# A change to a kernel

A Trainium2 kernel in Tile. Each change is traced through the code before it is run; then its result is given, and at the end why.

## The inputs

From the reference program:

~~~python
D_MODEL = 1024
BATCH = 1
SEQ = 512
DEPTH = 1
GRID_W = 64
CTX_LEN = 256
D_MIX = D_MODEL
HEAD_DIM = 64
D_NA = D_MIX // 2
D_RW = D_MIX - D_NA
H_NA = D_NA // HEAD_DIM
H_RW = D_RW // HEAD_DIM
NA_KH = 8
NA_KW = 16
NA_CB = 16
NA_CBW = 2 * NA_CB
RW_LORA_W = 64
RW_LORA_A = 64
RW_LORA_G = 128
N_DIR = 2
D_RW_IN = 3 * D_RW + N_DIR * (RW_LORA_W + RW_LORA_A) + RW_LORA_G
D_IN = 3 * D_NA + D_RW_IN
MOE_GROUPS = 4
MOE_PER_GROUP = 8
N_EXPERTS = MOE_GROUPS * MOE_PER_GROUP
MOE_TOPK = 2
D_EXPERT = 512
ROPE_THETA = 10000.0
NORM_EPS = 1e-6
RW_LN_EPS = 64e-5
NEG = -1e30
kernel_name = 'hymba_natten_rwkv7_hmoe_dit_block'
_drawn_inputs = setup_inputs
def setup_inputs(seed: int = 0) -> dict:
    key = jax.random.key(seed)
    ks = iter(jax.random.split(key, 40))
    f32 = jnp.float32
    nrm = lambda shape, s: jax.random.normal(next(ks), shape, f32) * s
    L, D = DEPTH, D_MODEL
    w0_base = jnp.tile(-6.0 + 5.0 * jnp.linspace(0.0, 1.0, HEAD_DIM, dtype=f32) ** 0.9, H_RW)
    return {
        'x': nrm((BATCH, SEQ, D), 1.0),
        'c': nrm((BATCH, D), 1.0),
        'ctx': nrm((BATCH, CTX_LEN, D), 1.0),
        'c_ctx': nrm((D,), 1.0),
        'w_mod': nrm((L, D, 6 * D), 0.5 * D ** -0.5),
        'b_mod': nrm((L, 6 * D), 0.02),
        'norm1_g': 1.0 + nrm((L, D), 0.02),
        'norm2_g': 1.0 + nrm((L, D), 0.02),
        'w_in': nrm((L, D, D_IN), D ** -0.5),
        'na_q_g': 1.0 + nrm((L, HEAD_DIM), 0.02),
        'na_k_g': 1.0 + nrm((L, HEAD_DIM), 0.02),
        'na_rpb': nrm((L, H_NA, 2 * NA_KH - 1, 2 * NA_KW - 1), 0.2),
        'rw_mu_prev': 0.5 * jax.random.uniform(next(ks), (L, D_RW_IN), f32),
        'rw_mu_next': 0.5 * jax.random.uniform(next(ks), (L, D_RW_IN), f32),
        'rw_w0': w0_base + nrm((L, N_DIR, D_RW), 0.1),
        'rw_w_up': nrm((L, N_DIR, RW_LORA_W, D_RW), 0.1),
        'rw_a0': nrm((L, N_DIR, D_RW), 0.1),
        'rw_a_up': nrm((L, N_DIR, RW_LORA_A, D_RW), RW_LORA_A ** -0.5),
        'rw_g_up': nrm((L, RW_LORA_G, D_RW), RW_LORA_G ** -0.5),
        'rw_k_k': 0.85 + nrm((L, D_RW), 0.02),
        'rw_k_a': 1.0 + nrm((L, D_RW), 0.02),
        'rw_r_k': nrm((L, H_RW, HEAD_DIM), 0.1),
        'rw_ln_g': 1.0 + nrm((L, D_RW), 0.02),
        'rw_ln_b': nrm((L, D_RW), 0.02),
        'w_out': nrm((L, D_MIX, D), D_MIX ** -0.5),
        'moe_wg': nrm((L, D, MOE_GROUPS), D ** -0.5),
        'moe_bg': nrm((L, MOE_GROUPS), 0.01),
        'moe_we': nrm((L, MOE_GROUPS, D, MOE_PER_GROUP), D ** -0.5),
        'moe_be': nrm((L, MOE_GROUPS, MOE_PER_GROUP), 0.01),
        'moe_w1': nrm((L, N_EXPERTS, D, D_EXPERT), D ** -0.5),
        'moe_w3': nrm((L, N_EXPERTS, D, D_EXPERT), D ** -0.5),
        'moe_w2': nrm((L, N_EXPERTS, D_EXPERT, D), D_EXPERT ** -0.5),
    }
def setup_inputs(seed=0):
    import zlib
    import numpy as np
    out = dict(_drawn_inputs(seed))
    spreads = {}
    factors = {'b_mod': 2.728,
     'norm1_g': 7.693,
     'norm2_g': 12.977,
     'na_q_g': 8.0,
     'na_k_g': 22.587,
     'na_rpb': 21.734,
     'rw_w_up': 4.942,
     'rw_a0': 8.0,
     'rw_k_k': 200.0,
     'rw_k_a': 200.0,
     'rw_ln_g': 200.0,
     'rw_ln_b': 200.0,
     'moe_bg': 33.839,
     'moe_be': 38.545}
    for name, (base, spread) in spreads.items():
        noise = np.random.default_rng([zlib.crc32(name.encode()), seed]).standard_normal(out[name].shape)
        drawn = base * np.exp(spread * noise) if base else spread * noise
        out[name] = __import__('jax').numpy.asarray(drawn.astype(out[name].dtype))
    for name, factor in factors.items():
        out[name] = (out[name] * factor).astype(out[name].dtype)
    return out
~~~

## The kernel

This version passes the check below. Parts that the changes do not touch are left out, as marked.

~~~python
import numpy as np
from contextlib import ExitStack
import concourse.bass as bass
import concourse.tile as tile
from concourse import mybir
from concourse._compat import with_exitstack
F32 = mybir.dt.float32
F32R = mybir.dt.float32r
I32 = mybir.dt.int32
BF16 = mybir.dt.bfloat16
AF = mybir.ActivationFunctionType
ALU = mybir.AluOpType
# ... lines 13 to 16 left out
KT = 8
SEQ = 512
CTX = 256
TOK = SEQ + CTX
# ... lines 21 to 50 left out
def rope_pack():
# ... lines 52 to 57 left out
    for ax in range(2):
        for hf in range(2):
            out[0, ax, hf] = cos[:, ax].T
# ... lines 61 to 66 stand in the diff
    cs = np.clip(np.arange(64) - 8, 0, 48)
# ... lines 68 to 74 stand in the diff
        dr = np.broadcast_to(kr[None] - qr[:, None] + 7, ok.shape)
        dc = np.clip(kc[None] - qc[:, None], -15, 15) + 15
# ... lines 77 to 87 left out
def layout(i):
# ... lines 89 to 106 left out
    rk = np.asarray(i['rw_r_k'][0])
# ... lines 108 to 130 left out
    o['w1'] = np.asarray(i['moe_w1'][0])
# ... lines 132 to 144 stand in the diff
        s.dbg = dbg or {}
        s.strict, s.filler, s.early, s.PO, s.fin = False, None, False, None, {}
# ... lines 147 to 149 left out
    def mm(s, out, l, r, start=True, stop=True):
        i = s.nc.tensor.matmul(out, l, r, start=start, stop=stop)
        return s.tc.keep_in_program_order(i) if s.strict else i
# ... lines 153 to 162 left out
    def ps(s, shape=(128, 512), tag='g', name='pg'):
        pool, bufs = s.banks[tag]
        return pool.tile(list(shape), F32, name=name, tag=tag, bufs=bufs)
    def psum_pool(s, name, **tags):
        es = ExitStack()
        pool = es.enter_context(s.tc.tile_pool(name=name, bufs=1, space=PSUM, reuse_waits="tile"))
        for t, n in tags.items():
            s.banks[t] = (pool, n)
        return es
    def act(s, out, in_, f=AF.Copy, **k):
        return s.nc.scalar.activation(out, in_, f, **k)
# ... lines 174 to 177 left out
        for _ in range(3):
# ... lines 179 to 181 left out
    def split_mm(s, out, lh, ll, rh, rl, start, stop):
        s.mm(out, lh, rh, start, False)
        s.mm(out, lh, rl, False, False)
        s.mm(out, ll, rh, False, stop)
    def run(s):
        tc, nc, ctx = s.tc, s.nc, s.ctx
        L = s.L = ctx.enter_context(tc.tile_pool(name="keep", bufs=1, side="left"))
# ... lines 189 to 200 left out
        s.VD = dt([768, 512], F32, name="VDd")
# ... lines 202 to 206 left out
        s.gs = L.tile([128, 512], F32, name="gs")
        s.modv = L.tile([128, 16], F32, name="modv")
        s.gate = dt([2, 1024], F32, name="gated")
        s.small_params()
        A = ExitStack()
        s.PA = A.enter_context(tc.tile_pool(name="pa", bufs=1, side="left", reuse_waits="tile"))
        s.hth = [s.PA.tile([128, TOK], F32R, name=f"hth{k}") for k in range(KT)]
        s.htl = [s.PA.tile([128, TOK], F32R, name=f"htl{k}") for k in range(KT)]
        psa = s.psum_pool("psa", pr=3, sv=1)
        s.norm1()
# ... lines 217 to 225 stand in the diff
        nc.vector.tensor_tensor(s.mu0, prm[:, P_MU:P_MU + 15], prm[:, P_MU + 15:P_MU + 30], ALU.add)
        nc.vector.tensor_scalar(s.mu0, s.mu0, -1.0, 1.0, op0=ALU.mult, op1=ALU.add)
        s.qg = L.tile([128, 1], F32, name="qg")
        nc.vector.tensor_scalar(s.qg, prm[:, P_QG:P_QG + 1], 0.125, None, op0=ALU.mult)
        s.a0h = L.tile([128, 12], F32, name="a0h")
# ... lines 231 to 236 left out
        s.act(t, cc, AF.Tanh, scale=0.5)
        nc.vector.tensor_scalar(t, t, 0.5, 0.5, op0=ALU.mult, op1=ALU.add)
        nc.vector.tensor_tensor(s.scc[:, :, 0:2], t.rearrange("p (k m) -> p k m", m=2), cc.rearrange("p (k m) -> p k m", m=2), ALU.mult)
    def norm1(s):
        tc, nc = s.tc, s.nc
        with tc.tile_pool(name="p0", bufs=1, side="right", reuse_waits="tile") as P0:
            xs = []
            for i in range(6):
                xt = P0.tile([128, 1024], F32, name="xt", bufs=6)
# ... lines 246 to 274 left out
        pm = s.ps(tag='rm' if j % 2 else 'sv', name="pm")
        for kt in range(KT):
# ... lines 277 to 283 left out
        pc = s.ps((128, 8), tag='nt', name="pc")
# ... lines 285 to 294 left out
        pl, pcx = s.ps(tag='pr', name="ptl"), s.ps((128, 256), tag='ip', name="ptc")
# ... lines 296 to 300 left out
        hs = P0.tile([128, TOK], F32, name="hs", bufs=2)
# ... lines 302 to 309 left out
        hs = []
# ... lines 311 to 322 left out
            pt = s.ps((128, b - a), tag='ip', name="ip")
# ... lines 324 to 336 left out
        for pt, a, b in s.in_tile(nm):
# ... lines 338 to 341 left out
    def rwkv_prep(s):
        tc, nc, L, PA = s.tc, s.nc, s.L, s.PA
        with tc.tile_pool(name="pb", bufs=1, side="right", reuse_waits="tile") as PB:
# ... lines 345 to 349 left out
            for d in range(2):
# ... lines 351 to 353 left out
                s.th.append(t)
# ... lines 355 to 358 left out
            nc.gpsimd.memset(s.ND[:, 24:32, :], 0.0)
# ... lines 360 to 367 stand in the diff
                if p < 3:
# ... lines 369 to 381 left out
    def transposed(s, src, tag, name, tag2=None):
        p0, p1 = s.ps(tag=tag, name=name + "0"), s.ps((128, 256), tag=tag2 or tag, name=name + "1")
# ... lines 384 to 386 left out
    def rw_pair(s, p):
# ... lines 388 to 393 left out
        s.act(sq, k, AF.Square, scale=kkc)
        pn = s.ps((128, 12), tag='pr', name="pnk")
# ... lines 396 to 400 left out
        rex = PB.tile([128, 6, 128], F32, name="sq", bufs=2)
        s.act(rex.rearrange("p i (h f) -> p (i h) f", f=64), sn[:, 0:12, None].to_broadcast([128, 12, 64]))
        p0, p1 = s.transposed(rex.rearrange("p a b -> p (a b)"), 'pr', "pr")
# ... lines 404 to 415 left out
        p0, p1 = s.transposed(v, 'pr', "pv")
        s.act(vt[:, 0:4].rearrange("p a b -> p (a b)"), p0)
# ... lines 418 to 424 stand in the diff
        nc.vector.tensor_copy(s.bonus[:, :, 2 * p:2 * p + 2], pb.rearrange("p (a b) -> p a b", b=2))
        s.solve(p, NO)
    def rw_dir(s, p, d, k, r, kk, NO):
# ... lines 428 to 436 left out
        for hf in range(2):
            tk, c0 = slice(384 * hf, 384 * hf + 384), 6 * hf
            pq = s.ps((128, 384), tag='pr', name="psg")
# ... lines 440 to 445 left out
            pa = s.ps((128, 384), tag='pr', name="paf")
# ... lines 447 to 449 left out
            pe = s.ps((128, 390), tag='pr', name="pce")
# ... lines 451 to 485 left out
    def solve(s, p, NO):
# ... lines 487 to 489 left out
        T = PB.tile([128, 32, 32], F32, name="Tc")
# ... lines 491 to 567 left out
    def na_square(s, g, pts):
        PA = s.PA
        gain = s.prm[:, P_KG:P_KG + 1] if g == 'k' else s.qg
        nr = PA.tile([128, TOK], F32, name="nr", bufs=2)
        sq = PA.tile([128, TOK], F32, name="nx", bufs=2)
        for pt, a, b in pts:
# ... lines 574 to 580 left out
        nr, sq = t
        pn = s.ps((128, 12), tag='nt', name="pnn")
# ... lines 583 to 589 left out
    def na_norm(s, g, p, t):
        nc = s.nc
        nr, rex = t
        if g == 'k':
            p0, p1 = s.transposed(rex, 'nt', "pnt", 'rm')
            nc.vector.tensor_tensor(nr[:, 0:512], nr[:, 0:512], p0, ALU.mult)
            nc.vector.tensor_tensor(nr[:, 512:768], nr[:, 512:768], p1, ALU.mult)
            nc.sync.dma_start(s.KTd[p], nr)
            return 0.65
# ... lines 599 to 608 stand in the diff
            s.act(nr[:, a:b], pt)
        return nr
    def na_store(s, p, nr):
        nc, PA = s.nc, s.PA
        p0, p1 = s.transposed(nr, 'nt', "pnv", 'rm')
# ... lines 614 to 618 left out
    def na_qk(s, g, p):
# ... lines 620 to 624 left out
        nr = PA.tile([128, TOK], F32, name="nr", bufs=2)
        sq = PA.tile([128, TOK], F32, name="nx", bufs=2)
        for pt, a, b in pts:
            s.act(nr[:, a:b], pt, AF.Copy, scale=gain)
            s.act(sq[:, a:b], pt, AF.Square)
        pn = s.ps((128, 12), tag='nt', name="pnn")
# ... lines 631 to 636 left out
        rex = PA.tile([128, TOK], F32, name="nx", bufs=2)
        s.act(rex[:, 0:n].rearrange("p (b f) -> p b f", f=64), st[:, 0:nb, None].to_broadcast([128, nb, 64]))
        if g == 'k':
            p0, p1 = s.transposed(rex, 'nt', "pnt")
            nc.vector.tensor_tensor(nr[:, 0:512], nr[:, 0:512], p0, ALU.mult)
            nc.vector.tensor_tensor(nr[:, 512:768], nr[:, 512:768], p1, ALU.mult)
            nc.sync.dma_start(s.KTd[p], nr)
        else:
            p0 = s.ps(tag='nt', name="pnt0")
# ... lines 646 to 653 stand in the diff
        nr = PA.tile([128, TOK], F32, name="nr", bufs=2)
        for pt, a, b in s.in_tile(f'nv{p}'):
            s.act(nr[:, a:b], pt)
        p0, p1 = s.transposed(nr, 'nt', "pnv")
        vt = PA.tile([128, 6, 128], F32, name="nx", bufs=2)
        s.act(vt[:, 0:4].rearrange("p a b -> p (a b)"), p0)
        s.act(vt[:, 4:6].rearrange("p a b -> p (a b)"), p1)
        nc.sync.dma_start(s.NV[:, 128 * p:128 * p + 128].rearrange("(i t) f -> t i f", t=128), vt)
    def rest_mods(s, q):
        nc, PA = s.nc, s.PA
        wsrc = s.A['w_mod'].rearrange("(k p) n -> p k n", p=128)
        for j in range(2):
            c0 = 2048 + 1024 * q + 512 * j
            pm = s.ps(tag='rm', name="pm")
# ... lines 668 to 677 left out
                pc = s.ps((128, 4), tag='rm', name="pc")
# ... lines 679 to 683 left out
            else:
                row = PA.tile([1, 512], F32, name="nr", bufs=2)
                nc.sync.dma_start(row, s.A['b_mod'][2 + q, 512 * j:512 * j + 512][None])
                pr = s.ps((1, 512), tag='rm', name="pgt")
                s.mm(pr, s.cst[:, C_SEL:C_SEL + 1], mr)
                nc.vector.tensor_tensor(row, row, pr, ALU.add)
                nc.sync.dma_start(s.gate[q // 3:q // 3 + 1, 512 * j:512 * j + 512], row)
# ... lines 691 to 697 stand in the diff
        s.TTz = [PC.tile([128, 2, 4, 2, 64], F32, name=f"TTz{b}") for b in range(2)]
        for b in range(2):
            for t in (s.ARz[b], s.TTz[b]):
# ... lines 701 to 713 stand in the diff
        s.fill(PRE)
        for d in range(2):
            s.couple(0, d)
            s.turn(0, d)
# ... lines 718 to 766 stand in the diff
    def chunk(s, j, d):
        return (j + 8 if j < 4 else j - 4) if d == 0 else 11 - j
    def scan_load(s, j):
        nc, PC = s.nc, s.PC
        hs = [slice(64 * h, 64 * h + 64) for h in range(2)]
# ... lines 772 to 792 left out
                pg = s.ps(tag='sp', name="pgr")
# ... lines 794 to 798 left out
            pg = s.ps(tag='sp', name="pgr")
# ... lines 800 to 806 left out
        pt = s.ps(tag='sp', name="pkb")
# ... lines 808 to 813 left out
        s.pr = s.ps(tag='ch', name="pr")
# ... lines 815 to 817 left out
    def scan_step(s, j):
        nc, PC = s.nc, s.PC
        AR, TT, UV, KB, G, BK = s.st[j]
        lat = j >= 4
        cs = [s.chunk(j, d) for d in range(2)]
        S = s.S
        hs = [slice(64 * h, 64 * h + 64) for h in range(2)]
        col = lambda d, p: slice(256 * d + 64 * p, 256 * d + 64 * p + 64)
        f4 = lambda t: t.rearrange("k (d p v) -> k d p v", d=2, v=64)
        pr = s.pr
# ... lines 828 to 834 left out
        pu = s.ps(tag='ch', name="pu")
# ... lines 836 to 843 left out
        if j < 11:
# ... lines 845 to 847 left out
            pd = s.ps(tag='ch', name="pds")
# ... lines 849 to 854 left out
            if j:
                nc.vector.tensor_tensor(Sn, f4(pd), S, ALU.add)
                nc.vector.tensor_tensor(Sn, Sn, dc[:, :, :, None].to_broadcast(sh), ALU.mult)
            else:
                nc.vector.tensor_tensor(Sn, f4(pd), dc[:, :, :, None].to_broadcast(sh), ALU.mult)
            s.S = Sn
            s.couple(j + 1, 1)
# ... lines 862 to 868 stand in the diff
                        for d in range(2):
                            o = po[oh[d], 64 * (2 * p + h):64 * (2 * p + h) + 64]
                            if q == 0:
# ... lines 872 to 899 stand in the diff
    def finish_a(s, i):
        nc, PC = s.nc, s.PC
        o = s.oacc[:, i]
        g, V = s.fin[i]
        h8 = lambda t: t.rearrange("p (h v) -> p h v", v=64)
        st = PC.tile([128, 24], F32, name="fst", bufs=2)
        bc = lambda t: t[:, :, None].to_broadcast([128, 8, 64])
        nc.vector.tensor_reduce(st[:, 0:8], h8(o), AX.X, ALU.add)
        nc.vector.tensor_scalar(st[:, 0:8], st[:, 0:8], 1.0 / 64, None, op0=ALU.mult)
        nc.vector.tensor_tensor(h8(o), h8(o), bc(st[:, 0:8]), ALU.subtract)
        sq = PC.tile([128, 512], F32, name="fsq", bufs=1)
        s.act(sq, o, AF.Square)
        nc.vector.tensor_reduce(st[:, 8:16], h8(sq), AX.X, ALU.add)
        nc.vector.tensor_scalar(st[:, 8:16], st[:, 8:16], 1.0 / 64, LN_EPS, op0=ALU.mult, op1=ALU.add)
        s.rsqrt(st[:, 0:8], st[:, 8:16], st[:, 16:24])
        nc.vector.tensor_tensor(h8(o), h8(o), bc(st[:, 0:8]), ALU.mult)
        nc.vector.tensor_tensor(o, o, g, ALU.mult)
        nc.vector.tensor_tensor(o, o, V, ALU.add)
    def finish_b(s, i):
        nc = s.nc
        o = s.oacc[:, i]
        pt = s.ps(tag='sp', name="pft")
        for p in range(4):
# ... lines 923 to 930 stand in the diff
        s.bt = [PN.tile([128, 4, 256], F32, name=f"bt{b}") for b in range(4)]
        s.qz = [PN.tile([128, 2, 512], F32, name=f"qz{b}") for b in range(2)]
        for b in range(4):
            nc.gpsimd.memset(s.bt[b][:, 3], 0.0)
        for b in range(2):
            nc.gpsimd.memset(s.qz[b][0:64, 1], 0.0)
            nc.gpsimd.memset(s.qz[b][64:128, 0], 0.0)
        s.kp = [s.att_load(0)]
        s.V = {}
        for a in (0, 2, 1, 3, 5, 4, 6):
            s.V[a] = PN.tile([128, 512], F32, name=f"V{a}")
            nc.sync.dma_start(s.V[a], s.NV[0:512].rearrange("(r c) f -> r c f", c=64)[:, 8 * a:8 * a + 16])
            if a == 2:
                for b in range(2):
                    s.V[7 + b] = PN.tile([128, 512], F32, name=f"V{7 + b}")
                    nc.sync.dma_start(s.V[7 + b], s.NV[512 + 128 * b:640 + 128 * b])
# ... lines 947 to 956 left out
    def attention(s):
        S, PT, po = {}, {}, {}
# ... lines 959 to 965 stand in the diff
            for h in range(2):
                if 0 <= u < 16:
                    s.att_turn(u, h, S, PT)
                    yield 0.45
# ... lines 970 to 975 left out
    def att_score(s, u, h, S):
        nc, PN = s.nc, s.PN
        p, cb = divmod(u, 4)
# ... lines 979 to 981 left out
        sc = s.ps(tag='ip', name="psc")
# ... lines 983 to 995 left out
        s.act(t, t, AF.Copy, scale=m[:, 3:4])
    def att_turn(s, u, h, S, PT):
        pt = s.ps(tag='nt', name="ppt")
# ... lines 999 to 1002 left out
    def att_out(s, u, PT, po):
        nc = s.nc
        p, cb = divmod(u, 4)
        b0 = (0, 8, 24, 32)[cb]
        if cb == 0:
            po[p] = s.ps(tag='rm', name="pon")
        for a in range(4):
            v = s.V[b0 // 8 + 2 * a] if a < 2 else s.V[5 + a]
            for h in range(2):
                hh = 2 * p + h
                s.mm(po[p][64 * h:64 * h + 64, 128 * cb:128 * cb + 128], v[:, 64 * hh:64 * hh + 64],
                     PT[u, h][:, 128 * a:128 * a + 128], a == 0, a == 3)
# ... lines 1015 to 1030 stand in the diff
        nc.sync.dma_start(brow, s.A['bge'])
        s.sc2 = s.L.tile([128, 8], F32, name="sc2")
        nc.vector.scalar_tensor_tensor(s.sc2, s.modv[:, 8:16], 1.0, s.prm[:, P_N2:P_N2 + 8], op0=ALU.add, op1=ALU.mult)
# ... lines 1034 to 1127 stand in the diff
            p4 = pt.rearrange("p (a b) -> p a b", b=128)
            if b:
                nc.vector.tensor_copy(o, p4)
            else:
                s.act(o, p4)
            s.act(jk, x[:, c], AF.Square, accum_out=st[:, b:b + 1])
        nc.vector.tensor_tensor(st[:, 1:2], st[:, 0:1], st[:, 1:2], ALU.add)
        nc.vector.tensor_scalar(st[:, 1:2], st[:, 1:2], 1.0 / D, EPS, op0=ALU.mult, op1=ALU.add)
        s.rsqrt(s.rs2[:, i:i + 1], st[:, 1:2], st[:, 3:4])
    def halves(s, i):
        nc = s.nc
        xn = s.PE.tile([128, 1024], F32, name="xn", bufs=2)
# ... lines 1140 to 1165 stand in the diff
                    s.moe_batch(PM, b)
        s.overflow()
    def first_max(s, PO, oh, x, mx, n, pre):
# ... lines 1169 to 1179 left out
    def route(s, PO, lg):
        nc = s.nc
        T = lambda n, *sh: PO.tile([128, *sh], F32, name=n)
# ... lines 1183 to 1185 left out
        pr = T("pr", 4, 4, 8)
        og = ohg[:, :, :, None].to_broadcast([128, 4, 4, 8])
        nc.vector.tensor_tensor(pr, e, og, ALU.mult)
        es = T("es", 4, 8)
# ... lines 1190 to 1192 left out
        nc.vector.scalar_tensor_tensor(es, oh1, NEG, es, op0=ALU.mult, op1=ALU.add)
# ... lines 1194 to 1196 left out
        A = T("A", 5, 4, 8)
# ... lines 1198 to 1210 left out
        pt = s.ps((32, 512), name="ppt")
# ... lines 1212 to 1219 left out
        ex, w1, w2 = T("ex", 4), T("w1", 4), T("w2", 4)
# ... lines 1221 to 1236 left out
        s.cmax = s.L.tile([1, 1], mybir.dt.int32, name="cmax")
        nc.vector.tensor_copy(s.cmax, cm[0:1])
        s.dump('pp', s.pp)
# ... lines 1240 to 1251 stand in the diff
        OH = PM.tile([128, 4, 4, 64], F32R, name="OH", bufs=2)
        for i in range(4):
            nc.vector.tensor_tensor(OH[:, i], s.cst[:, None, C_IOTA:C_IOTA + 64].to_broadcast([128, 4, 64]),
                                    s.pp[:, i, e0:e0 + 4, None].to_broadcast([128, 4, 64]), ALU.is_equal)
        HS = PM.tile([128, 8, 256], F32, name="HS", bufs=HSB)
        done = [0]
        def gather(n):
            for kt in range(done[0], n):
                if kt % 2 == 0:
                    done.append(s.ps(name="pga"))
                o = done[-1][:, 256 * (kt % 2):256 * (kt % 2) + 256]
                c = slice(128 * kt, 128 * kt + 128)
                for i in range(4):
                    r = OH[:, i].rearrange("p e n -> p (e n)")
                    s.mm(o, s.xh[:, i, c], r, i == 0, False)
                    s.mm(o, s.xl[:, i, c], r, False, i == 3)
                s.act(HS[:, kt], o, AF.Identity, scale=s.sc2[:, kt:kt + 1], bias=s.modv[:, kt:kt + 1])
            done[0] = max(done[0], n)
# ... lines 1270 to 1274 left out
        for hd in range(2):
            c = slice(512 * hd, 512 * hd + 512)
            for i in range(4):
                po = s.ps(name="psc2")
                for q in range(2):
                    l = ohts[q][:, 128 * i:128 * i + 128]
                    s.mm(po, l, ys[q][0][:, c], q == 0, False)
                    s.mm(po, l, ys[q][1][:, c], False, q == 1)
# ... lines 1283 to 1289 stand in the diff
        hh = []
# ... lines 1291 to 1302 stand in the diff
        pb = s.ps(name="pbt")
        s.mm(pb, sel, s.ppT)
        oht = PM.tile([128, 512], F32R, name="oht", bufs=3)
        nc.vector.tensor_scalar(oht, pb, s.cst[:, C_SLOT:C_SLOT + 1], None, op0=ALU.is_equal)
# ... lines 1307 to 1310 left out
        cs = PM.tile([128, 1], F32, name="cs", bufs=2)
# ... lines 1312 to 1315 left out
        pt = s.ps(name="pth")
        for f in range(4):
            nc.tensor.transpose(pt[:, 128 * f:128 * f + 128], hid[:, 128 * f:128 * f + 128], s.ident)
        hT = PM.tile([128, 4, 128], F32, name="hT", bufs=2)
        s.act(hT.rearrange("p a b -> p (a b)"), pt)
        yh = PM.tile([128, 1024], F32R, name="yh", bufs=2)
        yl = PM.tile([128, 1024], F32R, name="yl", bufs=2)
        for hd in range(2):
# ... lines 1324 to 1332 stand in the diff
            nc.vector.tensor_tensor(yl[:, c], yv, yh[:, c].bitcast(F32), ALU.subtract)
        return (yh, yl), oht
    def overflow(s):
        tc, nc, L = s.tc, s.nc, s.L
        why = "counts of 512 tokens"
        mx = nc.values_load(s.cmax, min_val=0, max_val=512, skip_runtime_bounds_check_because=why)
        with tc.If(mx > 64):
            with tc.tile_pool(name="pv", bufs=1, side="right") as PV:
# ... lines 1341 to 1348 left out
                with tc.For_i(0, 224, 1) as it:
                    more = nc.values_load(act[0:1, bass.ds(it, 1)], min_val=0, max_val=1, skip_runtime_bounds_check_because="a comparison")
                    with tc.If(more > 0):
# ... lines 1352 to 1358 stand in the diff
        nc.vector.tensor_copy(cur, tab[:, bass.ds(it, 1), :].rearrange("p a b -> p (a b)"))
# ... lines 1360 to 1364 left out
        for src, dst in ((s.pp, pc), (s.cw, wc)):
# ... lines 1366 to 1372 left out
        pt = s.ps((64, 512), name="pvt")
# ... lines 1374 to 1376 left out
        HS = PV.tile([128, 8, 64], F32, name="HSv")
        pg = s.ps(name="pvg")
        for kt in range(KT):
# ... lines 1380 to 1388 left out
        cs = PV.tile([64, 1], F32, name="csv")
# ... lines 1390 to 1401 left out
        ph = s.ps((128, 256), name="pvh")
        for f in range(4):
            nc.tensor.transpose(ph[:, 64 * f:64 * f + 64], hid[:, 128 * f:128 * f + 128], s.ident[0:64, 0:64])
        hT = PV.tile([128, 4, 64], F32, name="hTv")
# ... lines 1406 to 1408 left out
        for hd in range(2):
# ... lines 1410 to 1433 left out
    A = {k[3:-5]: nc.dram_tensor(k, v.shape, mybir.dt.from_np(v.dtype), kind="ExternalInput").ap() for k, v in arrays.items()}
# ... lines 1435 to 1439 left out
~~~

## The check

Each version is built for the chip and then run in the instruction-level simulator with its race detector on. The run must end, and the outputs must be finite and agree with the reference within bounds. A version can fail by a data race, a semaphore race, a deadlock, NaN or inf, wrong values, a read of memory that it has not written, or a refusal by the build. The simulator fills memory that was never written with NaN and refuses most reads of bytes that still belong to an earlier tile. Tile gives a tile its slot at its first write; tiles of one tag take their slots in the order in which the code first writes them, while other ready work may be reordered; a deadlock over slots is found when the kernel is built.

## Change 1, to the kernel above

~~~diff
--- before.py
+++ after.py
@@ -61,6 +61,13 @@
             out[1, ax, hf] = (-sin if hf == 0 else sin)[:, ax].T
     out = out.reshape(2, 64, SEQ)
     return np.ascontiguousarray(np.concatenate([out, out], 1).transpose(1, 0, 2))
+ROWS = np.array([0, 7, 1, 6, 2, 5, 3, 4])
+def by_row(t):
+    v = t[:, 0:512].rearrange("p (r c) -> p r c", c=64)
+    return v[:, 0:4], v[:, 4:8][:, ::-1]
+def by_tile(t):
+    v = t.rearrange("p (k h c) -> p h k c", h=2, c=64)
+    return v[:, 0], v[:, 1]
 def bias_layout(rpb):
     h = rpb.shape[0]
     out = np.full((h, 128, 3, 256), NEG, rpb.dtype)
@@ -68,7 +75,7 @@
     for ty, cb in enumerate((0, 1, 3)):
         b0 = int(np.clip(cs[cb * 16], 0, 32))
         q = np.arange(128)
-        qr, qc = q // 16, cb * 16 + q % 16
+        qr, qc = ROWS[q // 16], cb * 16 + q % 16
         k = np.arange(256)
         kr, kc = k // 16 % 8, b0 + k // 128 * 16 + k % 16
         ok = (kc[None] >= cs[qc][:, None]) & (kc[None] < cs[qc][:, None] + 16)
@@ -132,13 +139,12 @@
     o['w3'] = np.asarray(i['moe_w3'][0])
     o['w2'] = np.asarray(i['moe_w2'][0])
     return {k: np.ascontiguousarray(v) for k, v in o.items()}
-ORDER = (1, 2, 0, 3)
 FILL = (2.2, 2.2, 2.6)
 PRE = 20
-AHEAD = 5
+AHEAD = 4
 LATE = (4, 8, 12)
 HSB = 2
-RING = (3, 7)
+RING = (9, 11)
 class K:
     def __init__(s, ctx, tc, A, out, dbg=None):
         s.ctx, s.tc, s.nc, s.A, s.out = ctx, tc, tc.nc, A, out
@@ -217,9 +223,8 @@
         s.rwkv_prep()
         psa.close()
         s.psc = s.psum_pool("psc", ch=2, sp=2)
-        s.mix = ExitStack()
         s.scan_and_attention(A)
-        s.moe_phase(s.mix)
+        s.moe_phase()
     def small_params(s):
         nc, L, prm = s.nc, s.L, s.prm
         s.mu0 = L.tile([128, 15], F32, name="mu0")
@@ -360,8 +365,9 @@
             s.rw_pair(0)
             gd = PB.tile([128, 512], F32, name="rot", bufs=2)
             s.rw_tile('gd', gd)
-            s.act(s.gs, gd, AF.Tanh, scale=0.5)
-            nc.vector.tensor_scalar(s.gs, s.gs, 0.5, 0.5, op0=ALU.mult, op1=ALU.add)
+            s.act(gd, gd, AF.Tanh, scale=0.5)
+            for o, a in zip(by_tile(s.gs), by_row(gd)):
+                nc.vector.tensor_scalar(o, a, 0.5, 0.5, op0=ALU.mult, op1=ALU.add)
             for p in range(4):
                 if p < 3:
                     s.rw_pair(p + 1)
@@ -418,7 +424,8 @@
         s.act(vt[:, 4:6].rearrange("p a b -> p (a b)"), p1)
         nc.sync.dma_start(s.VD[:, 128 * p:128 * p + 128].rearrange("(i t) f -> t i f", t=128), vt)
         rk = PB.tile([128, 512], F32, name="rot", bufs=2)
-        nc.gpsimd.tensor_tensor(rk, r, k[:, 0:512], ALU.mult)
+        for o, a, b in zip(by_tile(rk), by_row(r), by_row(k)):
+            nc.gpsimd.tensor_tensor(o, a, b, ALU.mult)
         pb = s.ps((128, 8), tag='pr', name="pbo")
         for i in range(4):
             s.mm(pb[:, 2 * i:2 * i + 2], rk[:, 128 * i:128 * i + 128], prm[:, P_RK + 2 * p:P_RK + 2 * p + 2])
@@ -599,10 +606,14 @@
         p0 = s.ps(tag='nt', name="pnt0")
         for i in range(4):
             s.tr(p0[:, 128 * i:128 * i + 128], rex[:, 128 * i:128 * i + 128])
-        v = lambda t: t.rearrange("f (r b c) -> f r b c", b=4, c=16)
-        nc.vector.tensor_tensor(rex[:, 0:512].rearrange("f (b r c) -> f r b c", b=4, r=8), v(nr[:, 0:512]), v(p0), ALU.mult)
+        s.query_order(rex[:, 0:512], nr, p0)
         nc.sync.dma_start(s.QT[p], rex[:, 0:512])
         return 0.43
+    def query_order(s, out, a, b):
+        o = out.rearrange("f (b k h c) -> f h k b c", b=4, k=4, h=2)
+        v = lambda t: t.rearrange("f r (b c) -> f r b c", b=4)
+        for h, x, y in zip(range(2), by_row(a), by_row(b)):
+            s.nc.vector.tensor_tensor(o[:, h], v(x), v(y), ALU.mult)
     def na_values(s, pts):
         nr = s.PA.tile([128, TOK], F32, name="nr", bufs=2)
         for pt, a, b in pts:
@@ -646,8 +657,7 @@
             for i in range(4):
                 nc.tensor.transpose(p0[:, 128 * i:128 * i + 128], rex[:, 128 * i:128 * i + 128], s.ident)
             qo = PA.tile([128, TOK], F32, name="nx", bufs=2)[:, 0:512]
-            v = lambda t: t.rearrange("f (r b c) -> f r b c", b=4, c=16)
-            nc.vector.tensor_tensor(qo.rearrange("f (b r c) -> f r b c", b=4, r=8), v(nr[:, 0:512]), v(p0), ALU.mult)
+            s.query_order(qo, nr, p0)
             nc.sync.dma_start(s.QT[p], qo)
     def na_v(s, p):
         nc, PA = s.nc, s.PA
@@ -691,7 +701,13 @@
     def scan_and_attention(s, A):
         tc, nc = s.tc, s.nc
         PCs, PNs, s.POs = ExitStack(), ExitStack(), ExitStack()
+        s.PO = None
         PC = s.PC = PCs.enter_context(tc.tile_pool(name="pc", bufs=1, side="right", reuse_waits="tile"))
+        s.oacc = PC.tile([128, 4, 512], F32, name="oacc")
+        s.gup = PC.tile([128, 512], F32, name="gup")
+        nc.sync.dma_start(s.gup, s.A['gup'])
+        s.lngb = PC.tile([128, 2, 512], F32, name="lngb")
+        nc.sync.dma_start(s.lngb, s.A['lngb'][None].to_broadcast([128, 2, 512]))
         s.BK2 = [PC.tile([128, 2, 4, 128], F32, name=f"BKj{b}") for b in range(2)]
         s.KB2 = [PC.tile([128, 2, 4, 128], F32, name=f"KBj{b}") for b in range(2)]
         s.ARz = [PC.tile([128, 2, 4, 2, 128], F32, name=f"ARz{b}") for b in range(2)]
@@ -701,13 +717,7 @@
                 f = t.rearrange("p d a h t -> p (d a) h t")
                 nc.gpsimd.memset(f[0:64, :, 1], 0.0)
                 nc.gpsimd.memset(f[64:128, :, 0], 0.0)
-        s.gup = PC.tile([128, 512], F32, name="gup")
-        nc.sync.dma_start(s.gup, s.A['gup'])
-        s.lngb = PC.tile([128, 2, 512], F32, name="lngb")
-        nc.sync.dma_start(s.lngb, s.A['lngb'][None].to_broadcast([128, 2, 512]))
-        s.oacc = PC.tile([128, 4, 512], F32, name="oacc")
         s.S = None
-        s.oseen = set()
         s.st = [s.scan_load(0), s.scan_load(1)]
         s.filler = s.other_work(A, PNs)
         s.strict = True
@@ -718,49 +728,42 @@
         s.head(0)
         for j in range(12):
             s.scan_step(j)
-            if j == 8:
-                s.finish_pre(1, s.POW, 1)
-            if j == 9:
-                s.finish_a(1)
-                s.finish_pre(2, s.POW, 1)
-                s.finish_a(2)
+            if j >= 8:
+                s.finish_a(11 - j)
+                if j < 10:
+                    s.finish_pre(9 - j)
+            if 8 < j < 11:
+                s.finish_b(12 - j)
             if j == 10:
-                s.finish_b(1)
-                s.finish_b(2)
                 s.early = True
-                s.finish_pre(0, s.PO, 2)
-                s.finish_pre(3, s.PO, 2)
-        s.finish_a(0)
-        s.finish_a(3)
         s.fill(1e9)
-        s.gated(1)
-        s.gated(2)
-        acc = s.accs()
-        s.all(s.proj((0, 3), acc, range(4)))
-        s.finish_b(0)
-        s.finish_b(3)
-        PCs.close()
-        s.psc.close()
-        s.ctx.enter_context(s.psum_pool("psg", g=4))
-        s.out_end(acc)
+        s.out_end(PCs)
     def other_work(s, A, PNs):
+        nc = s.nc
         yield from s.na_prep(3)
         A.close()
-        s.MIX = s.mix.enter_context(s.tc.tile_pool(name="mix", bufs=1, side="left", reuse_waits="tile"))
-        s.mixh = s.MIX.tile([128, 8, 512], F32R, name="mixh")
-        s.mixl = s.MIX.tile([128, 8, 512], F32R, name="mixl")
-        s.POW = s.POs.enter_context(s.tc.tile_pool(name="pw", bufs=1, side="left", reuse_waits="tile"))
-        PN = PNs.enter_context(s.tc.tile_pool(name="pn", bufs=1, side="left", reuse_waits="tile"))
-        s.att_setup(PN)
+        pool = lambda es, n: es.enter_context(s.tc.tile_pool(name=n, bufs=1, side="left", reuse_waits="tile"))
+        s.X1 = pool(s.ctx, "x1")
+        s.x1 = s.X1.tile([128, 4, 1024], F32, name="x1")
+        s.MIX = pool(s.POs, "mix")
+        s.mixa = [s.MIX.tile([128, 4, 512], F32R, name=n) for n in ("mA", "mB")]
+        s.POW = pool(s.POs, "pw")
+        s.g1 = s.POW.tile([128, 1024], F32, name="g1")
+        nc.sync.dma_start(s.g1, s.gate[0:1].to_broadcast([128, 1024]))
+        s.att_setup(pool(PNs, "pn"))
         yield 10.0
         yield from s.attention()
         PNs.close()
-        s.out_setup()
-        s.acc = s.accs()
-        yield from s.proj((1, 2), s.acc, range(4))
+        s.out_setup(pool(s.POs, "po"))
+        s.finish_pre(3)
+        s.finish_pre(2)
+        yield 0.9
+        yield from s.proj_na()
         while not s.early:
             yield 100.0
-        yield from s.proj((1, 2), s.acc, range(4, 8))
+        s.finish_b(2)
+        s.accs = [[s.ps(tag=t, name="acc") for t in tt] for tt in (('ip', 'ip'), ('nt', 'rm'))]
+        yield from s.proj_rw((3, 2), s.accs)
     def all(s, gen):
         for _ in gen:
             pass
@@ -862,7 +865,8 @@
             s.fill(f[2])
         if lat:
             po = s.ps(tag='sp', name="po")
-            oh = [slice(64 * (c % 2), 64 * (c % 2) + 64) for c in cs]
+            k, side = (cs[0], 0) if cs[0] < 4 else (cs[1], 1)
+            oh = [slice(64 * (d ^ side), 64 * (d ^ side) + 64) for d in range(2)]
             for q in range(2):
                 for p in range(4):
                     for h in range(2):
@@ -872,28 +876,26 @@
                                 s.mm(o, AR[:, d, p, h, 64:128], S[:, d, p], p == 0 and h == 0, False)
                             else:
                                 s.mm(o, G[:, d, p, h, 64:128], UV[:, d, 2 * p + h], False, p == 3 and h == 1)
-            for d in range(2):
-                c = cs[d]
-                dst = s.oacc[oh[d], c // 2]
-                if c in s.oseen:
-                    nc.vector.tensor_tensor(dst, po[oh[d], :], dst, ALU.add)
-                else:
-                    s.act(dst, po[oh[d], :])
-                s.oseen.add(c)
+            dst = s.oacc[:, k]
+            if j < 8:
+                s.act(dst, po)
+            else:
+                nc.vector.tensor_tensor(dst, po, dst, ALU.add)
         s.st.append(s.scan_load(j + 2) if j < 10 else None)
         if j < 11:
             s.turn(j + 1, 1)
             s.head(j + 1)
-    def finish_pre(s, i, P, bufs):
-        nc = s.nc
+    def finish_pre(s, i):
+        nc, P = s.nc, s.PO
         h8 = lambda t: t.rearrange("p (h v) -> p h v", v=64)
-        V = P.tile([128, 512], F32, name="fV", bufs=bufs)
-        nc.sync.dma_start(V, s.VD[128 * i:128 * i + 128])
+        V = P.tile([128, 512], F32, name="fV", bufs=2)
+        for h, c in enumerate((i, 7 - i)):
+            nc.sync.dma_start(V[64 * h:64 * h + 64], s.VD[64 * c:64 * c + 64])
         nc.gpsimd.tensor_tensor(h8(V), h8(V), s.bonus[:, i, :, None].to_broadcast([128, 8, 64]), ALU.mult)
         nc.gpsimd.tensor_tensor(V, V, s.lngb[:, 1], ALU.add)
         pg = s.ps(tag='sp', name="pgg")
         s.mm(pg, s.gs[:, 128 * i:128 * i + 128], s.gup)
-        g = P.tile([128, 512], F32, name="fg", bufs=bufs)
+        g = P.tile([128, 512], F32, name="fg", bufs=2)
         nc.vector.tensor_tensor(g, s.lngb[:, 0], pg, ALU.mult)
         nc.vector.tensor_tensor(V, V, pg, ALU.mult)
         s.fin[i] = g, V
@@ -923,8 +925,9 @@
             s.tr(pt[:, 128 * p:128 * p + 128], o[:, 128 * p:128 * p + 128])
         tk = slice(128 * i, 128 * i + 128)
         p4 = pt.rearrange("p (a b) -> p a b", b=128)
-        s.act(s.mixh[:, 4:8, tk], p4)
-        nc.vector.tensor_tensor(s.mixl[:, 4:8, tk], p4, s.mixh[:, 4:8, tk].bitcast(F32), ALU.subtract)
+        h, l = s.mixb
+        s.act(h[:, :, tk], p4)
+        nc.vector.tensor_tensor(l[:, :, tk], p4, h[:, :, tk].bitcast(F32), ALU.subtract)
     def att_setup(s, PN):
         nc = s.nc
         s.PN = PN
@@ -959,7 +962,7 @@
         for u in range(-1, 17):
             p, cb = divmod(u, 4)
             if u == 14:
-                s.wpre = {(0, h): s.wout(0, h) for h in range(2)}
+                s.wpre = [s.wout(k, 0, s.POW, 2) for k in range(2)]
             if 0 < u < 17:
                 s.att_out(u - 1, PT, po)
                 yield 0.95
@@ -1015,16 +1018,17 @@
         if cb == 3:
             nat = lambda t: t.rearrange("f (r b c) -> f b r c", b=4, c=16)
             src = po[p].rearrange("f (b r c) -> f b r c", b=4, c=16)
-            s.act(nat(s.mixh[:, p]), src)
-            nc.vector.tensor_tensor(nat(s.mixl[:, p]), src, nat(s.mixh[:, p].bitcast(F32)), ALU.subtract)
+            h, l = s.mixa
+            s.act(nat(h[:, p]), src)
+            nc.vector.tensor_tensor(nat(l[:, p]), src, nat(h[:, p].bitcast(F32)), ALU.subtract)
     COLS = [slice(512 * hd, 512 * hd + 512) for hd in range(2)]
-    def accs(s):
-        return [[s.ps(tag=t, name="acc") for t in tt] for tt in (('ip', 'ip'), ('nt', 'rm'))]
-    def out_setup(s):
-        nc = s.nc
-        PO = s.PO = s.POs.enter_context(s.tc.tile_pool(name="po", bufs=1, side="left", reuse_waits="tile"))
-        s.g1 = PO.tile([128, 1024], F32, name="g1")
-        nc.sync.dma_start(s.g1, s.gate[0:1].to_broadcast([128, 1024]))
+    def out_setup(s, PO):
+        nc = s.nc
+        s.PO = PO
+        s.mixb = [PO.tile([128, 4, 512], F32R, name=n) for n in ("mixh", "mixl")]
+        for i in (3, 2, 1, 0):
+            for h, c in enumerate((i, 7 - i)):
+                nc.sync.dma_start(s.x1[64 * h:64 * h + 64, i], s.A['x'][64 * c:64 * c + 64])
         wge = PO.tile([128, KT, 36], F32, name="wge")
         nc.sync.dma_start(wge, s.A['wge'])
         brow = PO.tile([1, 36], F32, name="brow")
@@ -1034,94 +1038,99 @@
         s.wgs = PO.tile([128, KT, 36], F32, name="wgs")
         nc.vector.tensor_tensor(s.wgs, wge, s.sc2[:, :, None].to_broadcast([128, KT, 36]), ALU.mult)
         s.wge, s.brow = wge, brow
+        s.rs2 = s.L.tile([128, 4], F32, name="rs2")
         s.browb = PO.tile([128, 36], F32, name="browb")
         s.lg = PO.tile([128, 4, 36], F32, name="lg")
     def router_bias(s):
-        pr = s.ps((1, 36), name="pbr")
+        pr = s.ps((1, 36), tag='sp', name="pbr")
         for kt in range(KT):
             s.mm(pr, s.modv[:, kt:kt + 1], s.wge[:, kt], kt == 0, kt == KT - 1)
         s.nc.vector.tensor_tensor(s.brow, s.brow, pr, ALU.add)
-        pb = s.ps((128, 36), name="pbb")
+        pb = s.ps((128, 36), tag='sp', name="pbb")
         s.mm(pb, s.cst[0:1, C_ONE:C_ONE + 128], s.brow)
         s.act(s.browb, pb)
-    def wout(s, kt, hd):
-        nc = s.nc
-        P = s.POW if s.PO is None or (2 * kt + hd) % 2 else s.PO
-        w = P.tile([128, 512], F32, name="wo", bufs=3)
+    def wout(s, kt, hd, P, bufs):
+        nc = s.nc
+        w = s.POW.tile([128, 512], F32, name="wo", bufs=2)
         nc.sync.dma_start(w, s.A['w_out'][128 * kt:128 * kt + 128, s.COLS[hd]])
-        wh = P.tile([128, 512], F32R, name="woh", bufs=3)
-        wl = P.tile([128, 512], F32R, name="wol", bufs=3)
+        nc.gpsimd.tensor_tensor(w, w, s.g1[:, s.COLS[hd]], ALU.mult)
+        wh = P.tile([128, 512], F32R, name="woh", bufs=bufs)
+        wl = P.tile([128, 512], F32R, name="wol", bufs=bufs)
         s.act(wh, w)
-        (nc.gpsimd if hd else nc.vector).tensor_tensor(wl, w, wh.bitcast(F32), ALU.subtract)
+        nc.vector.tensor_tensor(wl, w, wh.bitcast(F32), ALU.subtract)
         return wh, wl
-    def proj(s, two, acc, kts):
-        todo = [(kt, hd) for kt in kts for hd in range(2)]
-        ws = [s.wpre.pop(x) if x in s.wpre else s.wout(*x) for x in todo[:AHEAD]]
+    def proj_na(s):
+        todo = [(kt, hd) for hd in range(2) for kt in range(4)]
+        rest = [(kt, hd) for kt in range(4, 8) for hd in range(2)]
+        ws, s.wrw = s.wpre, []
+        h, l = s.mixa
         for n, (kt, hd) in enumerate(todo):
-            if n + AHEAD < len(todo):
-                ws.append(s.wout(*todo[n + AHEAD]))
-            if kts[-1] == 7 and n >= 4:
-                if n < 7:
-                    continue
-                now = [(todo[m], ws[m], z) for z in range(2) for m in range(4, 8)]
-            else:
-                now = [(todo[n], ws[n], z) for z in range(2)]
-            for (kt, hd), (wh, wl), z in now:
-                t = slice(128 * two[z], 128 * two[z] + 128)
-                s.split_mm(acc[z][hd], s.mixh[:, kt, t], s.mixl[:, kt, t], wh, wl, kt == 0, kt == KT - 1)
+            while len(ws) < min(n + 2, 8):
+                ws.append(s.wout(*todo[len(ws)], s.POW, 2))
+            if kt == 0:
+                acc = [s.ps(tag=t, name="acc") for t in ('ip', 'ip', 'nt', 'rm')]
+            for i in (3, 2, 1, 0):
+                t = slice(128 * i, 128 * i + 128)
+                s.split_mm(acc[i], h[:, kt, t], l[:, kt, t], *ws[n], kt == 0, kt == 3)
+                if kt == 3:
+                    s.residual(i, hd, acc[i])
                 yield 0.65
-    def gated(s, i):
-        s.ot = getattr(s, 'ot', {})
-        acc = s.acc[(1, 2).index(i)] if i in (1, 2) else s.acc[(0, 3).index(i)]
-        for hd in range(2):
-            t = s.ot[i, hd] = s.PO.tile([128, 512], F32, name="ot", bufs=4)
-            s.nc.vector.tensor_tensor(t, acc[hd], s.g1[:, s.COLS[hd]], ALU.mult)
-    def out_end(s, acc):
+        s.wrw = [s.wout(kt, hd, s.PO, 8) for kt, hd in rest]
+    def residual(s, i, hd, acc):
+        x = s.x1[:, i, s.COLS[hd]]
+        s.nc.vector.tensor_tensor(x, acc, x, ALU.add)
+    def proj_rw(s, tiles, accs):
+        h, l = s.mixb
+        for n in range(8):
+            kt, hd = n // 2, n % 2
+            for i, acc in zip(tiles, accs):
+                t = slice(128 * i, 128 * i + 128)
+                s.split_mm(acc[hd], h[:, kt, t], l[:, kt, t], *s.wrw[n], kt == 0, kt == 3)
+                if kt == 3:
+                    s.residual(i, hd, acc[hd])
+                yield 0.65
+    def out_end(s, PCs):
         nc, tc, ctx = s.nc, s.tc, s.ctx
+        xt = s.MIX.tile([128, 8, 256], F32, name="xnt0", tag="mA")
+        s.router_bias()
+        s.norm2(3, xt, 0, 'ch')
+        acc = [[s.ps(tag=t, name="acc") for t in tt] for tt in (('ip', 'ip'), ('nt', 'rm'))]
+        for n, _ in enumerate(s.proj_rw((1,), acc[0:1])):
+            if n == 3:
+                s.norm2(2, xt, 1, 'ch')
+        lt = s.logits(xt, 'ch')
+        s.logits_end((3, 2), lt, 'ch')
+        s.finish_b(0)
+        PCs.close()
+        s.psc.close()
+        ctx.enter_context(s.psum_pool("psg", g=4))
+        s.PE = s.POs.enter_context(tc.tile_pool(name="pe", bufs=1, side="left", reuse_waits="tile"))
+        xt = s.MIX.tile([128, 8, 256], F32, name="xnt1", tag="mB")
+        for n, _ in enumerate(s.proj_rw((0,), acc[1:2])):
+            if n == 3:
+                s.norm2(1, xt, 0)
+        s.norm2(0, xt, 1)
+        s.logits_end((1, 0), s.logits(xt))
+        s.strict = False
         PX = s.PX = ctx.enter_context(tc.tile_pool(name="px", bufs=1, side="right", reuse_waits="tile"))
-        s.x1 = PX.tile([128, 4, 1024], F32, name="x1")
-        for i in ORDER:
-            nc.sync.dma_start(s.x1[:, i], s.A['x'][128 * i:128 * i + 128])
+        s.xl = PX.tile([128, 4, 1024], F32R, name="xl")
         s.xh = PX.tile([128, 4, 1024], F32R, name="xh")
-        s.xl = PX.tile([128, 4, 1024], F32R, name="xl")
         s.mod5b = PX.tile([128, 1024], F32, name="mod5b")
         s.pp = PX.tile([128, 4, 32], F32, name="pp")
         s.cw = PX.tile([128, 4, 32], F32, name="cw")
-        s.rs2 = s.L.tile([128, 4], F32, name="rs2")
-        s.router_bias()
-        s.PE = s.POs.enter_context(tc.tile_pool(name="pe", bufs=1, side="left", reuse_waits="tile"))
-        xt = s.PE.tile([128, 8, 256], F32, name="xnt")
-        g = s.proj((0, 3), acc, range(4, 8))
-        for n, _ in enumerate(g):
-            if n == LATE[0]:
-                s.norm2(1, xt, 0)
-            if n == LATE[1]:
-                s.norm2(2, xt, 1)
-            if n == LATE[2]:
-                lt = s.logits(xt)
-        s.acc = acc
         nc.sync.dma_start(s.mod5b, s.gate[1:2].to_broadcast([128, 1024]))
-        xt = s.PE.tile([128, 8, 256], F32, name="xnt")
-        s.gated(0)
-        s.norm2(0, xt, 0)
-        s.gated(3)
-        s.norm2(3, xt, 1)
-        s.logits_end((1, 2), lt)
-        s.logits_end((0, 3), s.logits(xt))
-        s.strict = False
-        for i in range(4):
+        for i in (3, 2, 1, 0):
             s.halves(i)
         s.dump('lg', s.lg)
         s.dump('x1', s.x1)
-    def norm2(s, i, xt, z):
-        nc, PO = s.nc, s.PE
+    def norm2(s, i, xt, z, tag='g'):
+        nc, PO = s.nc, s.PO
         st = PO.tile([128, 4], F32, name="st2", bufs=2)
         jk = PO.tile([128, 512], BF16, name="jk2", bufs=2)
         x = s.x1[:, i]
         for b in range(2):
             c = s.COLS[b]
-            (nc.vector if b or i in (0, 3) else nc.gpsimd).tensor_tensor(x[:, c], x[:, c], s.ot[i, b], ALU.add)
-            pt = s.ps(name="pt2")
+            pt = s.ps(tag=tag, name="pt2")
             for k in range(4):
                 s.tr(pt[:, 128 * k:128 * k + 128], x[:, 512 * b + 128 * k:512 * b + 128 * k + 128])
             o = xt[:, 4 * b:4 * b + 4, 128 * z:128 * z + 128]
@@ -1140,26 +1149,25 @@
         nc.vector.tensor_scalar(xn, s.x1[:, i], s.rs2[:, i:i + 1], None, op0=ALU.mult)
         s.act(s.xh[:, i], xn)
         nc.gpsimd.tensor_tensor(s.xl[:, i], xn, s.xh[:, i].bitcast(F32), ALU.subtract)
-    def logits(s, xt):
-        pl = s.ps((36, 256), name="plg")
+    def logits(s, xt, tag='g'):
+        pl = s.ps((36, 256), tag=tag, name="plg")
         for kt in range(KT):
             s.mm(pl, s.wgs[:, kt], xt[:, kt], kt == 0, kt == KT - 1)
-        lt = s.PE.tile([36, 256], F32, name="lt", bufs=2)
+        lt = s.PO.tile([36, 256], F32, name="lt", bufs=2)
         s.act(lt, pl)
         return lt
-    def logits_end(s, two, lt):
-        pt = s.ps((128, 2, 36), name="plt")
+    def logits_end(s, two, lt, tag='g'):
+        pt = s.ps((128, 2, 36), tag=tag, name="plt")
         for z, i in enumerate(two):
             s.tr(pt[:, z], lt[:, 128 * z:128 * z + 128], s.ident[0:36, 0:36])
             s.nc.vector.scalar_tensor_tensor(s.lg[:, i], pt[:, z], s.rs2[:, i:i + 1], s.browb, op0=ALU.mult, op1=ALU.add)
-    def moe_phase(s, mix):
+    def moe_phase(s):
         tc, nc = s.tc, s.nc
         with ExitStack() as es:
             s.rings = [es.enter_context(tc.tile_pool(name="wt0", bufs=1, side="right", reuse_waits="tile"))]
             s.nload = 0
             s.route(s.PE, s.lg)
             s.POs.close()
-            mix.close()
             s.rings.append(es.enter_context(tc.tile_pool(name="wt1", bufs=1, side="left", reuse_waits="tile")))
             with tc.tile_pool(name="pm", bufs=1, side="left", reuse_waits="tile") as PM:
                 for b in range(8):
@@ -1240,12 +1248,19 @@
         s.dump('cw', s.cw)
     def wload(s, e, m, b):
         nc = s.nc
-        r = 0 if s.nload % sum(RING) < RING[0] else 1
-        s.nload += 1
-        t = s.rings[r].tile([128, 4, 512], F32, name=f"wt{r}", bufs=RING[r])
-        src = s.A['w2'][e, :, 512 * b:512 * b + 512] if m == 'w2' else s.A[m][e, 512 * b:512 * b + 512]
-        nc.sync.dma_start(t, src.rearrange("(k p) f -> p k f", p=128))
-        return t
+        ts = []
+        for q in range(2):
+            r = 0 if s.nload % sum(RING) < RING[0] else 1
+            s.nload += 1
+            if m == 'w2':
+                t = s.rings[r].tile([128, 4, 256], F32, name=f"wt{r}", bufs=RING[r])
+                src = s.A['w2'][e, :, 512 * b + 256 * q:512 * b + 256 * q + 256]
+            else:
+                t = s.rings[r].tile([128, 2, 512], F32, name=f"wt{r}", bufs=RING[r])
+                src = s.A[m][e, 512 * b + 256 * q:512 * b + 256 * q + 256]
+            nc.sync.dma_start(t, src.rearrange("(k p) f -> p k f", p=128))
+            ts.append(t)
+        return ts
     def moe_batch(s, PM, b):
         nc = s.nc
         e0 = 4 * b
@@ -1283,7 +1298,10 @@
                 x = s.x1[:, i, c]
                 nc.vector.tensor_tensor(x, po, x, ALU.add)
                 if b == 7:
-                    nc.sync.dma_start(s.out[128 * i:128 * i + 128, c], x)
+                    s.store(i, c)
+    def store(s, i, c):
+        for h, r in enumerate((i, 7 - i)):
+            s.nc.sync.dma_start(s.out[64 * r:64 * r + 64, c], s.x1[64 * h:64 * h + 64, i, c])
     def moe_pair(s, PM, e, OH, HS, gather):
         nc = s.nc
         hs = [slice(64 * h, 64 * h + 64) for h in range(2)]
@@ -1291,12 +1309,12 @@
         for m in ('w1', 'w3'):
             ph = s.ps(tag='ip', name="ph")
             for b in range(2):
-                gather(4 * b + 4)
                 ws = [s.wload(e + h, m, b) for h in range(2)]
                 for k in range(4):
                     kt = 4 * b + k
+                    gather(kt // 2 * 2 + 2)
                     for h in range(2):
-                        s.mm(ph[hs[h], :], HS[:, kt, hs[h]], ws[h][:, k], kt == 0, kt == KT - 1)
+                        s.mm(ph[hs[h], :], HS[:, kt, hs[h]], ws[h][k // 2][:, k % 2], kt == 0, kt == KT - 1)
             hh.append(ph)
         sel = PM.tile([32, 128], F32R, name="sel", bufs=2)
         nc.vector.tensor_copy(sel.rearrange("p (a b) -> p a b", b=64), s.ident[0:32, e:e + 2, None].to_broadcast([32, 2, 64]))
@@ -1324,9 +1342,10 @@
             py = s.ps(tag=('rm' if hd else 'nt'), name="py")
             c = slice(512 * hd, 512 * hd + 512)
             ws = [s.wload(e + h, 'w2', hd) for h in range(2)]
-            for f in range(4):
-                for h in range(2):
-                    s.mm(py[hs[h], :], hT[:, f, hs[h]], ws[h][:, f], f == 0, f == 3)
+            for q in range(2):
+                for f in range(4):
+                    for h in range(2):
+                        s.mm(py[hs[h], 256 * q:256 * q + 256], hT[:, f, hs[h]], ws[h][q][:, f], f == 0, f == 3)
             yv = PM.tile([128, 512], F32, name="yv", bufs=2)
             nc.vector.scalar_tensor_tensor(yv, py, cs, s.mod5b[:, c], op0=ALU.mult, op1=ALU.mult)
             s.act(yh[:, c], yv)
@@ -1352,7 +1371,7 @@
                         e = nc.values_load(ei[0:1, bass.ds(it, 1)], min_val=0, max_val=31, skip_runtime_bounds_check_because="a table")
                         s.overflow_body(PV, it, e, tab)
                 for i in range(4):
-                    nc.sync.dma_start(s.out[128 * i:128 * i + 128], s.x1[:, i])
+                    s.store(i, slice(0, 1024))
     def overflow_body(s, PV, it, e, tab):
         nc = s.nc
         cur = PV.tile([128, 2], F32, name="cur")
~~~

### Trace

1. Hunks in diff order.
 - New `ROWS`, `by_row`, `by_tile`; `bias_layout` takes query rows through `ROWS`.
 - `AHEAD` and `RING` change, `ORDER` goes.
 - `run`: no `s.mix`.
 - `gs` and the bonus operand `rk` are written in row-paired order.
 - `query_order` replaces two rearranged multiplies into `QT`.
 - `scan_and_attention`: PC tiles reordered, new finish schedule at j = 8..11.
 - `other_work`: pools `x1`, `mix` (tags `mA`, `mB`), `pw`, `pn`, `po`; `finish_pre(3)`, `finish_pre(2)`, `proj_na`, `finish_b(2)`, `proj_rw((3, 2))`.
 - `scan_step`: whole-tile `oacc` update.
 - `finish_pre` and `finish_b`: `fV`/`fg` in PO, output to `mixb`.
 - `wout` folds the gate in; projections split into `proj_na` and `proj_rw`.
 - `out_end`, `norm2`, `logits`: new order and PSUM tags `ch`, `sp`, `g`.
 - `wload`: 4 KiB pieces. `moe_pair`: `py` in column halves. `store`: paired rows.

2. Row pairing. `ROWS` = 0,7,1,6,2,5,3,4, so tile k holds rows k and 7-k. `by_row` gives rows 0..3, then 4..7 reversed, that is 7,6,5,4. `by_tile` gives first halves and second halves. Writing `gs` and `rk` by zipping them puts row k at half 0 and row 7-k at half 1. `query_order` views its output as "(b k h c)", the same r = 2k+h order as q // 16 in `bias_layout`. `att_out` stores with `nat`, which now keeps tile order in `mixa`. Consistent.

3. `scan_step`. j=4: chunks (0, 7), k=0, side=0, d=0 takes partitions 0:64 and d=1 takes 64:128. j=7: (3, 4), k=3. j=8: (4, 3), k=3, side=1, so d=0 (chunk 4) takes half 1 and d=1 (chunk 3) takes half 0. j=11: (7, 0), k=0. Each k is copied once at j=4..7 and added to once at j=8..11. All 128 partitions of `po` are written by the two directions. Every `oacc` tile is complete before its `finish_a(11 - j)`.

4. Are `s.fin[3]` and `s.PO` there at j=8? `finish_pre(3)` is in the filler after attention, and `finish_pre(1)` at j=8 needs `s.PO`. The yields inside attention and `na_prep` are partly left out, so the filler's position at j=8 cannot be counted. This remains a small open risk of a Python error at build.

5. `fV`/`fg`, bufs=2. Order: pre 3, pre 2, `finish_a(3)`, pre 1, `finish_a(2)`, pre 0, `finish_a(1)`, `finish_a(0)`. At most two are live when each new one is written after a last read. No slot cycle.

6. Gate. `s.g1` is loaded from `s.gate[0:1]` after `A.close()`. `rest_mods` writes that row with a PA tile, hence before PA closes. Scaling the columns of `w_out` by g1 equals scaling the product. `wout` puts the multiply on gpsimd over SBUF operands only, which is legal.

7. `proj_na`. `wpre` holds (0,0) and (1,0), matching todo[0:2]. n=0 adds nothing; n=1 adds todo[2] into the slot of ws[0], whose matmuls are already written; n=7 adds nothing. Two slots suffice. Each hd uses ip, ip, nt, rm, and at kt=3 `residual` reads each accumulator before the next hd's tile of that tag. The eight `wrw` pairs have bufs=8.

8. `proj_rw` reads `s.mixb`, new tiles in PO. Who writes `h[:, kt, t]` for each i? The only writer shown is `finish_b(i)`, with tk = 128*i : 128*i+128. Listing the calls:
 - scan loop: `if 8 < j < 11: s.finish_b(12 - j)`: j=9 gives 3, j=10 gives 2; j=11 is excluded.
 - `other_work` after `early`: `s.finish_b(2)`, a second time.
 - `out_end`: `s.finish_b(0)`.
 The set is {3, 2, 2, 0}. Tile 1 has no call. The old calls `s.finish_b(1)`, `s.finish_b(2)` at j=10 are removed by the diff.

9. Could tile 1 be filled otherwise? `finish_a(1)` at j=10 only changes `s.oacc[:, 1]`. `out_setup` creates `s.mixb` with no memset or DMA, and the hunks of `out_setup`, the scan loop and `out_end` are printed whole. The helpers with left-out bodies (`fill`, `head`, `turn`) called no `finish_b` that the earlier schedule needed, since it named all four tiles explicitly. So columns 128:256 of both `mixb` tiles, for all four kt, have no writer.

10. First read: `s.proj_rw((1,), acc[0:1])` in `out_end`, n=0, i=1, t=128:256, passes `h[:, 0, 128:256]` as the stationary operand. PO is entered on the left side just after `PNs.close()`, above `pw`, exactly where `pn` began. The first tiles of `po` are the 8 KiB `mixh` and the 8 KiB `mixl`. In `att_setup` the `pn` pool held `bt` (4 x 4 KiB), `qz` (2 x 4 KiB) and V tiles there. The bytes of tile 1's columns therefore were written under earlier tiles and not under this one. The check refuses such a read rather than returning NaN. The read has no condition on data.

11. Does the double `finish_b(2)` do harm of its own? It transposes the same finished `oacc` tile and rewrites equal values, ordered by tile tracking. Harmless.

12. `out_end` order. `norm2(3)` and `norm2(2)` follow `fill(1e9)`, which ends `proj_rw((3, 2))`. xt under tag `mA` is 8*256*4 = 8192 bytes, the size of the 4*512*4 tile it replaces, whose last readers are in `proj_na`. The accumulators stay in ip, ip, nt, rm, so closing `psc` (ch, sp) does not touch them.

13. MoE. Rings: 9*4 + 11*4 = 80 KiB against 3*8 + 7*8 = 80 KiB, so the total is unchanged; `x1` moves from the right side to the left. `py` in halves: q=0 finishes f=3 before q=1 starts with first_mm. By the Trainium skill's page on PSUM, that clears bits over the bank and written quadrants but not data, so the first half survives. The two h groups sit in different quadrants. `gather(kt // 2 * 2 + 2)` fills both halves of a `pga` bank before HS[kt] is read.

14. Space. POs grows: `po` gains `mixb` 16 KiB and 32 KiB of weight pairs, and loses `ot`, `g1` and its own 18 KiB of `wo` tiles; `pw` and `mix` shrink. PC's and keep's totals are not fully printed, so no sum can be formed.

15. Weighing. The missing `finish_b(1)` is certain on every schedule, and its read comes in `out_end`, before any output is stored. Steps 4 and 14 leave only minor possibilities of an earlier build failure. The forecast is that the run is stopped when the projection of tile 1 reads `mixb` columns that still belong to an attention tile.

Verdict before the run: it reads memory that it has not written, or goes out of bounds (chance of passing: 3 in 100).

### Result

The version read memory that it had not written, or went out of bounds.

~~~text
RuntimeError: Attempt to read data for sbuf tensor mixh_6585 (id: 816) accessed memory that's potentially conflicting with
  - bt0_4814 (line 934, id: 663)
~~~

## Trying a fix

Steps 8 to 10 found this: `mixh_6585` is the tile whose columns 128:256 lack `finish_b(1)`, and `bt0_4814` (line 934) is the attention tile beneath. Index 2 is called twice, so the j=10 call moves to j=11, after `finish_a(1)` and before `out_end`.

~~~diff
--- before.py
+++ after.py
@@ -733,5 +733,5 @@
                 if j < 10:
                     s.finish_pre(9 - j)
-            if 8 < j < 11:
+            if j in (9, 11):
                 s.finish_b(12 - j)
             if j == 10:
~~~

The calls become 3 at j=9, 2 in the filler after `early`, 1 at j=11 and 0 in `out_end`. Each follows its `finish_a` and precedes the projection that reads it. No tile or space is added, and `pft` keeps its `sp` slot pattern. The remaining risk is a fault later in `out_end` or the MoE phase that the stopped run hid, such as a value or race error; the printed row orders agree, so it weighs little. Chance of passing: 88 in 100.

The patched version passed the check.

The run confirms that `finish_b` at 3, 2, 1 and 0 gives every tile of `mixb` its writer; the patched version was not run on a chip. The patch cures the fault and gives up no part of the change. The forecast's "keeps its `sp` slot pattern" is false: the `pft` of j=10 is gone and one at j=11 is new. A call just before `s.out_end(PCs)` would be another place.

## Why change 1 failed

The stated check refuses most reads of bytes that still belong to an earlier tile, and it refused this read of a stationary operand. A tile that was created and partly written owns only the bytes written under its name, so the writes for tiles 3 and 2, the only ones that the code places before this read, did not cover tile 1; `finish_b(0)` stands after the read and covers only tile 0. Before the change, the loop called `finish_b(1)` and `finish_b(2)` together at j=10.

The result on a chip would be wrong too (not run): by the code, leftover attention bytes would enter the projection for tile 1.

The trace in hindsight. Step 8 decided it by listing the calls as 3, 2, 2, 0, and step 10 placed the first read and the reused bytes of `pn`. The recounts agree: 8192 bytes for each `mixb` tile, 80 KiB for the rings before and after, 32 KiB for the eight weight pairs.

Step 4 rested on left-out yields and step 14 on unprinted totals. The build of this version and the pass of the patched version settle both: `s.PO` is set in time and the space suffices. Step 9 rested partly on unseen helpers; the result supports it. The repeated `finish_b(2)` of step 11, called harmless there, is absent from the patched version, where only the filler's call for tile 2 remains, so no passing run tested the repeat.

To carry over. When a change reschedules a per-tile finishing call across a loop, a generator and a tail, list the index of every call and compare that set with the indices the consumer reads, because a duplicate can hide a missing one.
